# A change to a kernel

A Trainium2 kernel in raw Bass. Each change is traced through the code before it is run; then its result is given, and at the end why.

## The inputs

From the reference program:

~~~python
D_MODEL = 1024
BATCH = 1
SEQ = 512
DEPTH = 2
CHUNK = 64
N_MIXERS = 2
N_SSD_LAYERS = (DEPTH + 1) // 2
N_SWA_LAYERS = DEPTH // 2
EPS = 1e-6
D_FF = 4 * D_MODEL
SSD_HEAD_DIM = 64
SSD_INNER = (3 * D_MODEL) // 2
SSD_HEADS = SSD_INNER // SSD_HEAD_DIM
SSD_GROUPS = 4
SSD_STATE = 128
SSD_CONV = 4
SSD_GN = SSD_GROUPS * SSD_STATE
SSD_CONV_DIM = SSD_INNER + 2 * SSD_GN
SSD_IN = SSD_INNER + SSD_CONV_DIM + SSD_HEADS
SWA_HEAD_DIM = 64
SWA_Q_HEADS = D_MODEL // SWA_HEAD_DIM
SWA_KV_HEADS = 4
SWA_WINDOW = 128
SWA_WINDOW_CHUNKS = SWA_WINDOW // CHUNK
SWA_Q_WIDTH = SWA_Q_HEADS * SWA_HEAD_DIM
SWA_KV_WIDTH = SWA_KV_HEADS * SWA_HEAD_DIM
SWA_IN = SWA_Q_WIDTH + 2 * SWA_KV_WIDTH
MEM_TOKENS = 256
MEM_HEADS = 4
MEM_HEAD_DIM = 128
MEM_WIDTH = MEM_HEADS * MEM_HEAD_DIM
REL_BUCKETS = 32
REL_MAX_DIST = 128
kernel_name = "hybrid_ssd_swa_sink_memxattn_trunk"
~~~

The reference program's inputs, by name, type and shape:

~~~text
x: float32 [1, 512, 1024]
mem: float32 [1, 256, 1024]
ssd_w_in: float32 [1, 1024, 4632]
ssd_conv_w: float32 [1, 4, 2560]
ssd_conv_b: float32 [1, 2560]
ssd_dt_bias: float32 [1, 24]
ssd_A_log: float32 [1, 24]
ssd_D: float32 [1, 24]
ssd_gate_norm: float32 [1, 1536]
ssd_w_out: float32 [1, 2048, 1024]
swa_w_in: float32 [1, 1024, 2048]
swa_sinks: float32 [1, 16]
swa_w_out: float32 [1, 1536, 1024]
rel_bias: float32 [32, 16]
mem_norm: float32 [2, 1024]
w_mem_kv: float32 [2, 1024, 1024]
norm_mix_pre: float32 [2, 1024]
norm_mix_post: float32 [2, 1024]
norm_mlp_pre: float32 [2, 1024]
norm_mlp_post: float32 [2, 1024]
w_up: float32 [2, 1024, 4096]
w_down: float32 [2, 4096, 1024]
~~~

## The kernel

This version passes the check below. Parts that the changes do not touch are left out, as marked.

~~~python
import math
from contextlib import ExitStack
import numpy as np
import concourse.bass as bass
from concourse import mybir
F32 = mybir.dt.float32
F32R = mybir.dt.float32r
ALU = mybir.AluOpType
ACT = mybir.ActivationFunctionType
AX = mybir.AxisListType
P = 128
T, D, FF, M = 512, 1024, 4096, 256
KT, NT, MT = D // P, T // P, M // P
EPS = 1e-6
HD, SH, SG, SR = 64, 24, 4, 6
SI = SH * HD
XBC = SI + 2 * SG * P
TAPS = 4
C_DT, C_QM0 = SI + XBC, SI + XBC + SH
QH, KVH, CH = 16, 4, 64
NCH = T // CH
MH = 4
NBUCKET, REL = 32, 192
LOOK = 3
B_MEM, N_MEM = 0, 0
B_Q0, N_Q0 = 4, 4
B_Z, N_Z, G_Z = 5, 5, 3
B_X, N_X, G_X = 8, 8, 5
B_W0, N_W0 = 13, 13
B_F0, N_F0 = 17, 15
B_KV, N_KV = 33, 27
B_QA, N_QA = 34, 28
B_Q1, N_Q1 = 35, 29
B_QB, N_QB = 36, 30
B_W1, N_W1 = 37, 31
B_F1, N_F1 = 40, 33
N_PANELS = 4 * (B_F1 + 16)
ARENA = 211968
POOL = 83456
# ... lines 40 to 42 left out
def bucket_onehot():
    rel = np.arange(-127, 65)
    n = np.abs(rel)
    f = np.float32
    large = 8 + (np.log(np.maximum(n, 1).astype(f) / f(8)) / f(math.log(16)) * f(8)).astype(np.int32)
    bucket = np.where(rel > 0, 16, 0) + np.where(n < 8, n, np.minimum(large, 15))
    return (np.arange(NBUCKET)[:, None] == bucket[None, :]).astype(f)
def build(nc, a, out):
    ctx = ExitStack()
    with ctx:
        def sem(name):
            return ctx.enter_context(nc.semaphore(name))
        base = (nc.sbuf_base + 31) // 32 * 32
        ctx.enter_context(nc.sbuf_tensor("arena", [P, ARENA // 4], F32))
        pool = base + POOL
        at = [base]
        def put(name, shape, dt=F32, off=None):
            size = int(np.prod(shape[1:])) * 4
            where = at[0] if off is None else pool + int(off * 1024)
            assert where + size <= base + ARENA, name
            if off is None:
                at[0] += (size + 31) // 32 * 32
            return nc.alloc_sbuf_tensor_at(name, shape, dt, offset=where)
# ... lines 66 to 74 left out
        after = put("after", [P, P])
# ... lines 76 to 103 left out
        sz_t = sz[:, :, :, :].rearrange("p t a n -> p t (a n)")
        xbcT = put("xbcT", [P, G_X, 4, T], F32, 24)
        xbc_t = xbcT[:, :, :, :].rearrange("p j b t -> p (j b) t")
        qmT0 = put("qmT0", [P, MH, T], F32, 24)
        mp0 = [put(f"mp0{i}", [P, 2, M], F32, 32 + 2 * i) for i in range(2)]
# ... lines 109 to 111 left out
        xpad = [put(f"xpad{i}", [P, TAPS - 1 + T], F32, 84 + 2.03125 * i) for i in range(2)]
        conv = [put(f"conv{i}", [P, T], F32, 88.0625 + 2 * i) for i in range(2)]
        tanh = [put(f"tanh{i}", [P, T], F32, 80 + 2 * i) for i in range(2)]
        dtw = put("dtw", [P, KT, SH], F32, 85)
        dthi = put("dthi", [P, KT, SH], F32R, 86)
# ... lines 117 to 137 left out
        hidhi = put("hidhi", [P, 4, 4, T], F32R, 24)
        hidlo = put("hidlo", [P, 4, 4, T], F32R, 56)
        kT = put("kT", [CH, KVH, T], F32, 0)
        V = put("V", [P, NT, KVH * CH], F32, 8)
        V2 = put("V2", [P, NT, KVH * CH], F32, 12)
        qmT1 = put("qmT1", [P, MH, T], F32, 16)
        y1hi = put("y1hi", [P, 8, T], F32R, 24)
        y1lo = put("y1lo", [P, 8, T], F32R, 40)
        qT = put("qT", [CH, QH // 2, NCH, 2, CH], F32, 56)
        mp1 = [put(f"mp1{i}", [P, 2, M], F32, 108 + 2 * i) for i in range(2)]
        ymhi1 = put("ymhi1", [P, MH, T], F32R, 92)
        ymlo1 = put("ymlo1", [P, MH, T], F32R, 100)
        pT = [nc.alloc_sbuf_tensor_at(f"pT{i}", [P, 4, 2, CH], F32, offset=kv_at + 8192 + 2048 * i)
              for i in range(2)]
        mpT1 = [put(f"mpT1{i}", [P, MT, T], F32, 116 + 4 * i) for i in range(2)]
        bias = nc.alloc_sbuf_tensor_at("bias", [P, 8, P], F32, offset=kv_at)
        satt = nc.alloc_sbuf_tensor_at("satt", [P, 6, 64], F32, offset=small_at)
        sc = [nc.alloc_sbuf_tensor_at("sc0", [P, 4, P], F32, offset=small_at + 2048),
              put("sc1", [P, 4, P], F32, 90)]
        o_tok = put("o_tok", [P, NT, D], F32, 24)
        g_mem, g_mix_pre, g_mix_post, g_mlp_pre, g_mlp_post = (
            [par[:, 16 * j + 8 * i:16 * j + 8 * i + 8] for i in range(2)] for j in range(5))
        g_gate = par[:, 80:92]
        conv_w = par[:, 92:172].rearrange("p (w j b) -> p w j b", w=TAPS, b=4)
        conv_b = par[:, 172:192].rearrange("p (j b) -> p j b", b=4)
        G = [ctx.enter_context(nc.psum_tensor(f"G{i}", [P, 512], F32)) for i in range(4)]
        X = [ctx.enter_context(nc.psum_tensor(f"X{i}", [P, 512], F32)) for i in range(4)]
        Ybank, Obank, Sbank = [X[2], G[1]], [X[3], G[2]], G[0]
        raw_in = [sem(f"raw_in{i}") for i in range(2)]
        hi_done, lo_done = sem("hi_done"), sem("lo_done")
        panel_done = sem("panel_done")
        out_ready = sem("out_ready")
        bank_free = [sem(f"bank_free{i}") for i in range(4)]
        mem_in, x_in, par_in, dtw_in, bc_in = (
            sem(n) for n in ("mem_in", "x_in", "par_in", "dtw_in", "bc_in"))
        rel_in, sink_in, bias_in = sem("rel_in"), sem("sink_in"), sem("bias_in")
        consts = sem("consts")
        dve_step, pool_step = sem("dve_step"), sem("pool_step")
        eps_done = sem("eps_done")
        par_tr, par_done = sem("par_tr"), sem("par_done")
        rel_mm, rel_sb, rel_out = sem("rel_mm"), sem("rel_sb"), sem("rel_out")
        tr_ready = sem("tr_ready")
        h_ready = sem("h_ready")
        sq_ready, sq_used = sem("sq_ready"), sem("sq_used")
        hsq_ready, hsq_added = sem("hsq_ready"), sem("hsq_added")
        cmean_ready, croot_ready, diag_ready, rrow_ready = (
            sem(n) for n in ("cmean_ready", "croot_ready", "diag_ready", "rrow_ready"))
        rstd_ready = sem("rstd_ready")
        root_ready = sem("root_ready")
        u_ready, uhi_ready, ulo_ready = sem("u_ready"), sem("uhi_ready"), sem("ulo_ready")
        psq_ready, psq_added = sem("psq_ready"), sem("psq_added")
        xbc_step = sem("xbc_step")
        z_tanh, conv_step, conv_ready, x_tanh, xbc_done = (
            sem(n) for n in ("z_tanh", "conv_step", "conv_ready", "x_tanh", "xbc_done"))
        dthi_done, dtlo_done, dt_mm, dt_copied, dt_tr = (
            sem(n) for n in ("dthi_done", "dtlo_done", "dt_mm", "dt_copied", "dt_tr"))
        dt_act, dt_dve = sem("dt_act"), sem("dt_dve")
        cs_mm, cs_exp = sem("cs_mm"), sem("cs_exp")
        s_tr, s_xread, s_bread, s_cb, s_cbm = (
            sem(n) for n in ("s_tr", "s_xread", "s_bread", "s_cb", "s_cbm"))
        s_in, s_seg, s_exp, s_m = sem("s_in"), sem("s_seg"), sem("s_exp"), sem("s_m")
        s_xdec, s_st, s_state, s_decayed = (
            sem(n) for n in ("s_xdec", "s_st", "s_state", "s_decayed"))
        s_off, s_y, s_yread, s_gated, s_gsq = (
            sem(n) for n in ("s_off", "s_y", "s_yread", "s_gated", "s_gsq"))
        gate_root, gate_done = sem("gate_root"), sem("gate_done")
        y_tr, y_hi, y_lo = sem("y_tr"), sem("y_hi"), sem("y_lo")
        ma_s, ma_neg, ma_exp, ma_p, ma_tr, ma_pT, ma_o, ma_hi, ma_lo = (
            sem(n) for n in ("ma_s", "ma_neg", "ma_exp", "ma_p", "ma_tr", "ma_pT", "ma_o", "ma_hi", "ma_lo"))
        hidsq_done, hhi_done, hid_done = sem("hidsq_done"), sem("hhi_done"), sem("hid_done")
        v2_done = sem("v2_done")
        a_s, a_sb, a_neg, a_exp, a_p, a_tr, a_pT, a_o, a_hi, a_lo = (
            sem(n) for n in ("a_s", "a_sb", "a_neg", "a_exp", "a_p", "a_tr", "a_pT", "a_o", "a_hi", "a_lo"))
        o_tr, o_sent = sem("o_tr"), sem("o_sent")
        o_copied = [sem(f"o_copied{i}") for i in range(2)]
        skew = nc.dram_tensor("bias_rows", (QH, CH * REL), F32, kind="Internal").ap()
        def group_ready(eng, n, p_end, b):
            if b < 3:
                eng.wait_ge(out_ready, 3 * n + b + 1)
            else:
                eng.wait_ge(panel_done, p_end)
        block = ctx.enter_context(nc.Block())
        @block.sync
        def _(sp):
            def load(src, blk, q):
                if not (isinstance(blk, int) and 4 * blk + q < 2):
                    sp.wait_ge(lo_done, 4 * blk + q - 1)
                sp.dma_start(raw[q % 2][:, :, :], src).then_inc(raw_in[q % 2], 16)
            def view(w, c0, groups):
                return w[:, c0:c0 + 512 * groups].rearrange("(q k p) (j n) -> q j p k n", k=2, p=P, n=512)
            sp.dma_start(mem_tok[:, :, :], a["mem"][0].rearrange("(t p) d -> p t d", p=P)).then_inc(mem_in, 16)
            v = [view(a["w_mem_kv"][i], 0, 2) for i in range(2)]
            for q in range(2):
                load(v[0][q, 0], B_MEM, q)
            sp.dma_start(x_tok[:, :, :], a["x"][0].rearrange("(t p) d -> p t d", p=P)).then_inc(x_in, 16)
            for n in range(4):
                for q in range(4):
                    if 4 * n + q >= 2:
                        load(v[n // 2][q, n % 2], B_MEM + n, q)
            v = view(a["ssd_w_in"][0], C_QM0, 1)
            for q in range(4):
                load(v[q, 0], B_Q0, q)
            v = view(a["ssd_w_in"][0], 0, G_Z)
            with sp.Fori(0, G_Z) as j:
                for q in range(4):
                    load(v[q, j], B_Z + j, q)
            v = view(a["ssd_w_in"][0], SI, G_X)
            with sp.Fori(0, G_X) as j:
                for q in range(4):
                    load(v[q, j], B_X + j, q)
            v = view(a["ssd_w_out"][0], 0, 2)
            with sp.Fori(0, 2) as j:
                for q in range(8):
                    load(v[q, j], B_W0 + 2 * j + q // 4, q % 4)
            def mlp(i, blk):
                up = view(a["w_up"][i], 0, 8)
                down = a["w_down"][i].rearrange("(f q k p) (j n) -> f q j p k n", f=2, q=8, k=2, n=512)
                for f in range(2):
                    with sp.Fori(0, 4) as j:
                        for q in range(4):
                            load(up[q, 4 * f + j], blk + 8 * f + j, q)
                    with sp.Fori(0, 2) as j:
                        for q in range(8):
                            load(down[f, q, j], blk + 8 * f + 4 + 2 * j + q // 4, q % 4)
            mlp(0, B_F0)
            v = view(a["swa_w_in"][0], QH * CH, 1)
            for q in range(4):
                load(v[q, 0], B_KV, q)
            for blk, c0 in ((B_QA, 0), (B_Q1, (QH + 2 * KVH) * CH), (B_QB, 512)):
                v = view(a["swa_w_in"][0], c0, 1)
                for q in range(4):
                    load(v[q, 0], blk, q)
            v = view(a["swa_w_out"][0], 0, 2)
            for n in range(12):
                load(v[n % 6, n // 6], B_W1 + n // 4, n % 4)
            mlp(1, B_F1)
            o = out[0].rearrange("(t p) d -> p t d", p=P)
            for x in range(KT // 2):
                cols = slice(2 * P * x, 2 * P * x + 2 * P)
                for half in range(2):
                    sp.wait_ge(o_copied[half], x + 1)
                sp.dma_start(o[:, :, cols], o_tok[:, :, cols]).then_inc(o_sent, 16)
            sp.wait_ge(o_sent, 16 * (KT // 2))
        @block.gpsimd
        def _(ps):
            ps.memset(ident[:, :], 0.0).then_inc(pool_step, 1)
            ps.memset(upper[:, :], 1.0).then_inc(pool_step, 1)
            ps.memset(after[:, :], 1.0).then_inc(pool_step, 1)
            ps.wait_ge(pool_step, 3)
            ps.affine_select(out=ident[:, :], in_=ident[:, :], compare_op=ALU.not_equal, fill=1.0,
                             base=0, pattern=[[-1, P]], channel_multiplier=1).then_inc(consts, 1)
            ps.memset(mean[:, :], 1.0 / D).then_inc(consts, 1)
            ps.affine_select(out=upper[:, :], in_=upper[:, :], compare_op=ALU.is_ge, fill=0.0,
                             base=0, pattern=[[1, P]], channel_multiplier=-1).then_inc(consts, 1)
            ps.affine_select(out=after[:, :], in_=after[:, :], compare_op=ALU.is_gt, fill=0.0,
                             base=0, pattern=[[-1, P]], channel_multiplier=1).then_inc(consts, 1)
            ps.memset(ones[:, :], 1.0).then_inc(consts, 1)
            ps.wait_ge(rel_out, 16)
            with ps.Fori(0, G_X) as j:
                for b in range(4):
                    ps.wait_ge(x_tanh, 4 * j + b + 1)
                    ps.tensor_tensor(xbcT[:, j, b, :], tanh[b % 2][:, :], conv[b % 2][:, :],
                                     ALU.mult).then_inc(xbc_step, 1)
                    ps.wait_ge(xbc_step, 4 * j + b + 1)
                    ps.tensor_tensor(xbcT[:, j, b, :], xbcT[:, j, b, :], conv[b % 2][:, :],
                                     ALU.add).then_inc(xbc_done, 1)
            ps.wait_ge(consts, 5)
            ps.wait_ge(dt_dve, 12)
            ps.wait_ge(cs_exp, 1)
            dA, aft, tot = (small[:, r, :].rearrange("p (t h) -> p t h", t=NT) for r in (R_DA, R_AFT, R_TOT))
            def decay(u):
                c, g = divmod(u, SG)
                gh = slice(SR * g, SR * g + SR)
                ps.wait_ge(s_state, u - SG + 1)
                ps.wait_ge(s_off, u - SG + 1)
                ps.tensor_tensor(state[:, gh, :], state[:, gh, :],
                                 tot[:, c, gh].unsqueeze(2).to_broadcast([P, SR, HD]),
                                 ALU.mult).then_inc(s_decayed, 1)
            for c in range(NT):
                for g in range(SG):
                    u = SG * c + g
                    for r in range(2):
                        h0 = SR * g + 3 * r
                        if u >= 1:
                            ps.wait_ge(s_seg, 2 * u + r - 1)
                        ps.tensor_tensor(seg_in[r][:, :, :], upper[:, :].unsqueeze(1).to_broadcast([P, 3, P]),
                                         dA[:, c, h0:h0 + 3].unsqueeze(2).to_broadcast([P, 3, P]),
                                         ALU.mult).then_inc(s_in, 1)
                    if SG < u <= SG * (NT - 1):
                        decay(u - 1)
                    if c == NT - 1:
                        continue
                    gh = slice(SR * g, SR * g + SR)
                    ps.wait_ge(s_xread, 6 * (c + 1))
                    if u >= 2:
                        ps.wait_ge(s_st, u - 1)
                    ps.tensor_tensor(Xdec[u % 2][:, :, :], Xdt[:, gh, :],
                                     aft[:, c, gh].unsqueeze(2).to_broadcast([P, SR, HD]),
                                     ALU.mult).then_inc(s_xdec, 1)
            def add_squares(m):
                for k in range(1, KT):
                    ps.wait_ge(hsq_ready, 8 * (m - 2) + k + 1)
                    if k >= 2:
                        ps.wait_ge(hsq_added, 7 * (m - 2) + k - 1)
                    ps.tensor_tensor(sqsum[:, :], sqsum[:, :], sq[k % 2][:, :], ALU.add).then_inc(hsq_added, 1)
            add_squares(2)
            add_squares(3)
            for b in (2, 3):
                ps.wait_ge(bank_free[b], N_KV + 1)
            ps.tensor_copy(V2[0:CH, :, :], V[0:CH, :, :]).then_inc(v2_done, 1)
            ps.tensor_copy(V2[CH:P, 1:NT, :], V[CH:P, 0:NT - 1, :]).then_inc(v2_done, 1)
            add_squares(4)
        @block.scalar
        def _(act):
            rows = (("mem_norm", 0, 16), ("norm_mix_pre", 16, 16), ("norm_mix_post", 32, 16),
                    ("norm_mlp_pre", 48, 16), ("norm_mlp_post", 64, 16), ("ssd_gate_norm", 80, 12))
            for name, r0, n in rows:
# ... lines 355 to 367 left out
            def hi(blk, q):
                if isinstance(blk, int) and 4 * blk + q >= N_PANELS:
                    return
                act.wait_ge(raw_in[q % 2], 32 * blk + 16 * (q // 2) + 16)
                if not (isinstance(blk, int) and blk == 0):
                    act.wait_ge(panel_done, 4 * blk + q - 3)
                act.activation(whi[q][:, :, :], raw[q % 2][:, :, :], ACT.Copy).then_inc(hi_done, 1)
            def ahead(blk, qs=range(4)):
                for q in qs:
                    hi(blk + (q + LOOK) // 4, (q + LOOK) % 4)
            def squares(m, src, bufs):
                cols = src.shape[2]
                for k in range(KT):
                    act.wait_ge(h_ready, 8 * m + k + 1)
                    if k >= 2:
                        act.wait_ge(sq_used, S0[m] + k - 1)
                    act.activation(bufs[k % 2][:, 0:cols], src[:, k, :], ACT.Square).then_inc(sq_ready, 1)
            def root(m, dst):
                act.wait_ge(sq_used, S0[m] + KT)
                act.activation(dst, X[0][:, 0:dst.shape[1]], ACT.Sqrt, bias=eps[:, 0:1]).then_inc(root_ready, 1)
            def u_hi(c0, dst, bufs):
                for k in range(KT):
                    act.wait_ge(u_ready, c0 + k + 1)
                    act.activation(dst[:, k, :], bufs[k % 2][:, 0:dst.shape[2]], ACT.Copy).then_inc(uhi_ready, 1)
            def root_column(n):
                act.wait_ge(cmean_ready, n + 1)
                act.activation(rcol[:, 0, :], X[0][:, 0:NT], ACT.Sqrt, bias=eps[:, 0:1]).then_inc(croot_ready, 1)
            def root_row(m):
                root_column(2 * m - 3)
                act.wait_ge(rrow_ready, 2 * m - 2)
                act.activation(rstd[:, :], X[1][:, :], ACT.Copy).then_inc(rstd_ready, 1)
            def pre_norm(m, gain):
                for k in range(KT):
                    act.wait_ge(h_ready, 8 * m + k + 1)
                    act.activation(uhi[:, k, :], hT[:, k, :], ACT.Copy, scale=gain[:, k:k + 1]).then_inc(uhi_ready, 1)
                    if k == 0:
                        act.wait_ge(cmean_ready, 2 * m - 3)
                        dst = sqsum
                    else:
                        if k >= 3:
                            act.wait_ge(hsq_added, 7 * (m - 2) + k - 2)
                        dst = sq[k % 2]
                    act.activation(dst[:, :], hT[:, k, :], ACT.Square).then_inc(hsq_ready, 1)
            def mem_copy(i, j):
                n = 2 * i + j
                for b in range(4):
                    group_ready(act, N_MEM + n, 4 * (B_MEM + n) + 4, b)
                    dst = memKT[i][:, b, :] if j == 0 else memV[i][:, b // 2, M * (b % 2):M * (b % 2) + M]
                    act.activation(dst, G[b][:, 0:M], ACT.Copy).then_inc(bank_free[b], 1)
# ... lines 417 to 422 left out
            act.dma_start(skew.rearrange("h (q r) -> h q r", r=REL),
                          rel_t[:, :].unsqueeze(1).to_broadcast([QH, CH, REL])).then_inc(rel_out, 16)
            squares(0, memT, sq0)
            hi(0, 2)
# ... lines 427 to 442 left out
            def memory_exp(i, mp, B, n):
                act.wait_ge(ma_neg, 8 * i + n + 1)
                if n >= 2:
                    act.wait_ge(ma_tr, 8 * i + n - 1)
                for t in range(2):
                    j = 2 * n + t
                    act.activation(mp[n % 2][:, t, :], B[n % 2][:, M * t:M * t + M], ACT.Exp,
                                   bias=msum[:, 1, j:j + 1], accum_out=msum[:, 2, j:j + 1]).then_inc(ma_exp, 1)
            def memory_step(i, mp, mpT, yh, B, n):
                h, tp = divmod(n, 2)
                act.wait_ge(ma_tr, 8 * i + n + 1)
                act.activation(mpT[h % 2][:, :, 256 * tp:256 * tp + 256],
                               B[2][:, :].rearrange("p (m n) -> p m n", m=MT), ACT.Copy).then_inc(ma_pT, 1)
                if n + 1 < 2 * MH:
                    memory_exp(i, mp, B, n + 1)
                if tp == 0 and h >= 1:
                    memory_out(i, yh, B, h - 1)
            def memory_out(i, yh, B, h):
                act.wait_ge(ma_o, 4 * i + h + 1)
                act.activation(yh[:, h, :], B[3][:, :], ACT.Copy).then_inc(ma_hi, 1)
# ... lines 463 to 466 left out
            for j in range(G_Z):
# ... lines 468 to 485 left out
                for b in range(4):
                    group_ready(act, N_Z + j, 4 * (B_Z + j) + 4, b)
                    if b >= 2 or j >= 1:
                        act.wait_ge(bank_free[(b + 2) % 4], N_Z + j + b // 2)
                    act.activation(tanh[b % 2][:, :], G[b][:, :], ACT.Tanh, scale=0.5).then_inc(z_tanh, 1)
            with act.Fori(0, G_X) as j:
                ahead(B_X + j)
                def x_copy(b):
                    group_ready(act, N_X + j, 4 * (B_X + j) + 4, b)
                    act.activation(xpad[b % 2][:, TAPS - 1:], G[b][:, :], ACT.Copy)
                    act.wait_ge(xbc_done, 4 * j + b + 1)
                    act.activation(conv[b % 2][:, :], G[b][:, :], ACT.Identity, scale=conv_w[:, TAPS - 1, j, b:b + 1],
                                   bias=conv_b[:, j, b:b + 1]).then_inc(bank_free[b], 1)
                def x_tanh_of(b):
                    act.wait_ge(conv_ready, 4 * j + b + 1)
                    act.activation(tanh[b % 2][:, :], conv[b % 2][:, :], ACT.Tanh).then_inc(x_tanh, 1)
                x_copy(0)
                x_copy(1)
# ... lines 504 to 511 left out
            def gate_square(u):
                c, g = divmod(u, SG)
                act.wait_ge(s_gated, u + 1)
                act.activation(ysq[:, :], sz_t[:, c, 384 * g:384 * g + 384], ACT.Square,
                               accum_out=gsum[:, 0, u:u + 1]).then_inc(s_gsq, 1)
# ... lines 517 to 538 left out
            act.activation(gsum[:, 1, :], gsum[:, 0, :], ACT.Sqrt, bias=eps[:, 0:1],
                           scale=SG / SI).then_inc(gate_root, 1)
            act.wait_ge(rel_out, 16)
            rowsv = skew[:, CH - 1:CH - 1 + CH * (REL - 1)].rearrange("(r s) (q n) -> s q r n", s=2, n=REL - 1)
            for s in range(2):
# ... lines 544 to 547 left out
            def post_square(m, k, buf, src):
                if k >= 2:
                    act.wait_ge(psq_added, 8 * m + k - 1)
                act.activation(buf, src, ACT.Square).then_inc(psq_ready, 1)
            def out_proj(n0, blk, pan, m):
                act.activation(eps[:, 4:5], eps[:, 0:1], ACT.Sqrt)
                for j in range(2):
                    for q in range(pan):
                        x = pan * j + q
                        ahead(blk + x // 4, (x % 4,))
                    for b in range(4):
                        group_ready(act, n0 + j, 4 * blk + pan * (j + 1), b)
                        act.activation(outT[:, j, b, :], G[b][:, :], ACT.Copy).then_inc(bank_free[b], 1)
                        act.wait_ge(bank_free[b], n0 + j + 1)
                        post_square(m, 4 * j + b, sq[b % 2][:, :], outT[:, j, b, :])
            def mlp(i, n0, blk):
# ... lines 564 to 570 left out
                    def square(b):
                        act.wait_ge(bank_free[b], n0 + 6 * f + j + 1)
                        act.activation(sq[b % 2][:, :], ub[b % 2][:, :], ACT.Square).then_inc(hidsq_done, 1)
                    def hid_hi(b):
                        act.wait_ge(hidsq_done, c + b + 1)
                        act.activation(hidhi[:, j, b, :], sq[b % 2][:, :], ACT.Copy).then_inc(hhi_done, 1)
# ... lines 577 to 584 left out
                for f in range(2):
                    with act.Fori(1 - f, 4) as j:
                        up(f, j)
                    for j in range(2):
# ... lines 589 to 615 left out
            def w_exp(u):
                w = P if u % NCH else CH
                act.wait_ge(a_neg, u + 1)
                act.activation(satt[:, 2, 4 * u:4 * u + 4], satt[:, 4, 4 * u:4 * u + 4], ACT.Exp).then_inc(a_exp, 1)
                for r in range(4):
                    act.activation(sc[u % 2][:, r, 0:w], sc[u % 2][:, r, 0:w], ACT.Exp,
                                   bias=satt[:, 1, 4 * u + r:4 * u + r + 1],
                                   accum_out=satt[:, 3, 4 * u + r:4 * u + r + 1]).then_inc(a_exp, 1)
            def w_out(u):
                hf, c = divmod(u, NCH)
                act.wait_ge(a_o, u + 1)
                act.activation(y1hi[:, 4 * hf:4 * hf + 4, CH * c:CH * c + CH],
                               X[3][:, 0:256].rearrange("p (r q) -> p r q", r=4), ACT.Copy).then_inc(a_hi, 1)
            def w_step(u):
                w = P if u % NCH else CH
                act.wait_ge(a_tr, u + 1)
                act.activation(pT[u % 2][0:w, :, :, :],
                               X[2][0:w, :].rearrange("p (r s q) -> p r s q", r=4, s=2), ACT.Copy).then_inc(a_pT, 1)
                if u + 1 < 2 * NCH:
                    w_exp(u + 1)
                if u >= 1:
                    w_out(u - 1)
# ... lines 638 to 662 left out
        def _(dve):
            steps = [0]
            def link(ins):
                steps[0] += 1
                ins.then_inc(dve_step, 1)
                dve.wait_ge(dve_step, steps[0])
            def lo(blk, q):
                if isinstance(blk, int) and 4 * blk + q >= N_PANELS:
                    return
                dve.wait_ge(hi_done, 4 * blk + q + 1)
                dve.tensor_tensor(wlo[q][:, :, :], raw[q % 2][:, :, :], whi[q][:, :, :].bitcast(F32),
                                  ALU.subtract).then_inc(lo_done, 1)
            def ahead(blk, qs=range(4)):
                for q in qs:
                    lo(blk + (q + LOOK) // 4, (q + LOOK) % 4)
            def u_tiles(c0, src, gain, rt, bufs, hi_t, lo_t):
                def u_lo(k):
                    dve.wait_ge(uhi_ready, c0 + k + 1)
                    dve.tensor_tensor(lo_t[:, k, :], bufs[k % 2][:, 0:cols], hi_t[:, k, :].bitcast(F32),
                                      ALU.subtract).then_inc(ulo_ready, 1)
# ... lines 683 to 691 left out
            def post_add(m, k):
                dve.wait_ge(psq_ready, 8 * m + k + 1)
                if k == 0:
                    dve.tensor_copy(sqsum[:, :], sq[0][:, :]).then_inc(psq_added, 1)
                else:
                    dve.wait_ge(psq_added, 8 * m + k)
                    dve.tensor_tensor(sqsum[:, :], sqsum[:, :], sq[k % 2][:, :], ALU.add).then_inc(psq_added, 1)
            def root_diagonal(n):
                dve.wait_ge(croot_ready, n + 1)
                link(dve.reciprocal(rcol[:, 1, :], rcol[:, 0, :]))
                dve.tensor_tensor(ub[1][:, :].rearrange("p (t n) -> p t n", t=NT),
                                  ident[:, :].unsqueeze(1).to_broadcast([P, NT, P]),
                                  rcol[:, 1, :].unsqueeze(2).to_broadcast([P, NT, P]), ALU.mult).then_inc(diag_ready, 1)
            def post_norm(m, gain, gain_pre=None, blk=None):
                def u_lo(k):
                    dve.wait_ge(uhi_ready, U0[m + 2] + k + 1)
                    dve.scalar_tensor_tensor(out=ulo[:, k, :], in0=hT[:, k, :], scalar=gain_pre[:, k:k + 1],
                                             in1=uhi[:, k, :].bitcast(F32), op0=ALU.mult,
                                             op1=ALU.subtract).then_inc(ulo_ready, 1)
# ... lines 711 to 714 left out
                for k in range(KT):
# ... lines 716 to 720 left out
                    dve.wait_ge(dve_step, steps[0])
                    dve.tensor_tensor(hT[:, k, :], hT[:, k, :], ub[k % 2][:, :], ALU.add).then_inc(h_ready, 1)
                if gain_pre is not None:
                    u_lo(KT - 1)
            def pre_root(m):
                dve.wait_ge(h_ready, 8 * m + 8)
                root_diagonal(2 * m - 3)
# ... lines 728 to 755 left out
            def dt_link(ins):
                n_dt[0] += 1
                ins.then_inc(dt_dve, 1)
                dve.wait_ge(dt_dve, n_dt[0])
            def row(r):
                return small[:, r, :]
            def by_tile(r):
                return small[:, r, :].rearrange("p (t h) -> p t h", t=NT)
            def head_row(v, n=NT):
                return v.unsqueeze(1).to_broadcast([P, n, SH])
            def softplus():
                dve.wait_ge(dt_tr, 1)
                dve.wait_ge(bc_in, 48)
                dt_link(dve.tensor_tensor(by_tile(R_RAW), X[1][:, 0:NT * SH].rearrange("p (t h) -> p t h", t=NT),
                                          head_row(bcast[:, 0, :]), ALU.add))
                dt_link(dve.scalar_tensor_tensor(out=row(R_ABS), in0=row(R_RAW), scalar=-1.0, in1=row(R_RAW),
                                                 op0=ALU.mult, op1=ALU.max))
                dve.wait_ge(dt_act, 2)
                dt_link(dve.tensor_scalar(row(R_1E), row(R_E), 1.0, None, ALU.add))
                dt_link(dve.tensor_scalar(row(R_E1), row(R_1E), 1.0, None, ALU.subtract))
                dt_link(dve.scalar_tensor_tensor(out=row(R_T), in0=row(R_E1), scalar=0.0, in1=row(R_E),
                                                 op0=ALU.is_equal, op1=ALU.mult))
                dt_link(dve.tensor_scalar(row(R_E1), row(R_E1), 1e-30, None, ALU.max))
                dt_link(dve.reciprocal(row(R_Q), row(R_E1)))
                dt_link(dve.tensor_tensor(row(R_Q), row(R_Q), row(R_E), ALU.mult))
                dve.wait_ge(dt_act, 3)
                dt_link(dve.tensor_tensor(row(R_Q), row(R_Q), row(R_LN), ALU.mult))
                dt_link(dve.tensor_tensor(row(R_Q), row(R_Q), row(R_T), ALU.add))
                dt_link(dve.scalar_tensor_tensor(out=row(R_DT), in0=row(R_RAW), scalar=0.0, in1=row(R_Q),
                                                 op0=ALU.max, op1=ALU.add))
                dt_link(dve.scalar_tensor_tensor(out=by_tile(R_DA), in0=by_tile(R_DT), scalar=-1.0,
                                                 in1=head_row(small[:, R_A, 0:SH]), op0=ALU.mult, op1=ALU.mult))
            def maxima(i, B, n):
                j = 2 * n
                dve.wait_ge(ma_s, 8 * i + n + 1)
                link(dve.tensor_reduce(msum[:, 0, j:j + 2], B[n % 2][:, :].rearrange("p (t n) -> p t n", t=2),
                                       AX.X, ALU.max))
                dve.tensor_scalar(msum[:, 1, j:j + 2], msum[:, 0, j:j + 2], -1.0, None, ALU.mult).then_inc(ma_neg, 1)
            def memory_lo(i, yh, yl, B, h):
                dve.wait_ge(ma_hi, 4 * i + h + 1)
                dve.tensor_tensor(yl[:, h, :], B[3][:, :], yh[:, h, :].bitcast(F32), ALU.subtract).then_inc(ma_lo, 1)
            def memory_step(i, mp, yh, yl, B, n):
                h, tp = divmod(n, 2)
                j = 2 * n
                dve.wait_ge(ma_exp, 16 * i + 2 * n + 2)
                link(dve.reciprocal(msum[:, 3, j:j + 2], msum[:, 2, j:j + 2]))
                dve.tensor_tensor(mp[tp][:, :, :], mp[tp][:, :, :],
                                  msum[:, 3, j:j + 2].unsqueeze(2).to_broadcast([P, 2, M]), ALU.mult).then_inc(ma_p, 1)
                if n + 1 < 2 * MH:
                    maxima(i, B, n + 1)
                if tp == 0 and h >= 1:
                    memory_lo(i, yh, yl, B, h - 1)
            ahead(B_Q0)
            for j in range(G_Z):
                for q in range(4):
                    ahead(B_Z + j, (q,))
                    n = 4 * j + q - 2
                    if n == -2:
                        softplus()
                    elif n == -1:
                        maxima(0, X, 0)
                    elif n < 2 * MH:
                        memory_step(0, mp0, ymhi0, ymlo0, X, n)
                    elif n == 2 * MH:
                        memory_lo(0, ymhi0, ymlo0, X, MH - 1)
                for b in range(4):
                    dve.wait_ge(z_tanh, 4 * j + b + 1)
                    dve.scalar_tensor_tensor(out=sz[:, b, j, :], in0=tanh[b % 2][:, :], scalar=1.0,
                                             in1=G[b][:, :], op0=ALU.add, op1=ALU.mult).then_inc(bank_free[b], 1)
            for i in range(2):
                dve.memset(xpad[i][:, 0:TAPS - 1], 0.0).then_inc(xbc_done, 1)
            dve.wait_ge(xbc_done, 2)
            with dve.Fori(0, G_X) as j:
                ahead(B_X + j)
                for b in range(4):
                    dve.wait_ge(bank_free[b], N_X + j + 1)
                    c, x = conv[b % 2][:, :], xpad[b % 2]
                    for n, w in enumerate((2, 1, 0)):
                        if n > 0:
                            dve.wait_ge(conv_step, 8 * j + 2 * b + n)
                        dve.scalar_tensor_tensor(out=c, in0=x[:, w:w + T], scalar=conv_w[:, w, j, b:b + 1], in1=c,
                                                 op0=ALU.mult, op1=ALU.add).then_inc(conv_ready if w == 0 else conv_step, 1)
            cs, dt = by_tile(R_CS), by_tile(R_DT)
            def masked(u):
                g = u % SG
                for r in range(2):
                    dve.wait_ge(s_exp, 2 * u + r + 1)
                    if u >= 1:
                        dve.wait_ge(s_y, u)
                    dve.tensor_tensor(Mseg[r][:, :, :], Eseg[r][:, :, :],
                                      CBm[:, g:g + 1, :].to_broadcast([P, 3, P]), ALU.mult).then_inc(s_m, 1)
            def finish(u):
                c, g = divmod(u, SG)
                gh = slice(SR * g, SR * g + SR)
                if c > 0:
                    dve.wait_ge(s_off, u - SG + 1)
                    dve.tensor_tensor(yoff[:, :, :], Obank[g % 2][:, 0:384].rearrange("p (h d) -> p h d", d=HD),
                                      cs[:, c, gh].unsqueeze(2).to_broadcast([P, SR, HD]), ALU.mult)
                dve.wait_ge(s_y, u + 1)
                dve.tensor_tensor(yacc[:, gh, :], Ybank[g % 2][:, 0:384].rearrange("p (h d) -> p h d", d=HD),
                                  yacc[:, gh, :], ALU.add).then_inc(s_yread, 1)
                dve.wait_ge(s_yread, u + 1)
                if c > 0:
                    link(dve.tensor_tensor(yacc[:, gh, :], yacc[:, gh, :], yoff[:, :, :], ALU.add))
                zv = sz_t[:, c, 384 * g:384 * g + 384]
                dve.scalar_tensor_tensor(out=zv, in0=yacc[:, gh, :].rearrange("p h d -> p (h d)"), scalar=0.5,
                                         in1=zv, op0=ALU.mult, op1=ALU.mult).then_inc(s_gated, 1)
                if c < NT - 1:
                    dve.wait_ge(s_st, u + 1)
                    new = Sbank[:, 0:384].rearrange("p (h d) -> p h d", d=HD)
                    if c == 0:
                        dve.tensor_copy(state[:, gh, :], new).then_inc(s_state, 1)
                    else:
                        dve.wait_ge(s_decayed, u - SG + 1)
                        dve.tensor_tensor(state[:, gh, :], new, state[:, gh, :], ALU.add).then_inc(s_state, 1)
            dve.wait_ge(cs_exp, 1)
            for c in range(NT):
                if c > 0:
                    dve.wait_ge(s_y, SG * c)
                    dve.wait_ge(s_xdec, SG * c)
                    dve.wait_ge(s_gated, SG * c)
                for j in range(3):
                    dve.wait_ge(s_tr, 4 * c + j + 1)
                    hs = slice(8 * j, 8 * j + 8)
                    xv = G[j][:, :].rearrange("p (h d) -> p h d", d=HD)
                    dve.tensor_tensor(Xdt[:, hs, :], xv, dt[:, c, hs].unsqueeze(2).to_broadcast([P, 8, HD]),
                                      ALU.mult).then_inc(s_xread, 1)
                    dve.tensor_tensor(yacc[:, hs, :], xv, bcast[:, 2, hs].unsqueeze(2).to_broadcast([P, 8, HD]),
                                      ALU.mult).then_inc(s_xread, 1)
                dve.wait_ge(s_xread, 6 * (c + 1))
                dve.wait_ge(s_cb, c + 1)
                dve.tensor_tensor(CBm[:, :, :], G[3][:, :].rearrange("p (g l) -> p g l", g=SG),
                                  upper[:, :].unsqueeze(1).to_broadcast([P, SG, P]), ALU.mult).then_inc(s_cbm, 1)
                dve.wait_ge(s_cbm, c + 1)
# ... lines 890 to 905 left out
            def out_proj(blk, pan, m):
                for j in range(2):
                    for q in range(pan):
                        x = pan * j + q
                        ahead(blk + x // 4, (x % 4,))
                    for b in range(4):
                        post_add(m, 4 * j + b)
            def mlp(i, n0, blk):
# ... lines 914 to 921 left out
                    def relu(b):
                        group_ready(dve, n0 + 6 * f + j, 4 * (blk + 8 * f + j) + 4, b)
                        dve.scalar_tensor_tensor(out=ub[b % 2][:, :], in0=G[b][:, :], scalar=0.0,
                                                 in1=rstd[:, :], op0=ALU.max, op1=ALU.mult).then_inc(bank_free[b], 1)
                    def hid_lo(b):
                        dve.wait_ge(hhi_done, c + b + 1)
                        dve.tensor_tensor(hidlo[:, j, b, :], sq[b % 2][:, :], hidhi[:, j, b, :].bitcast(F32),
                                          ALU.subtract).then_inc(hid_done, 1)
# ... lines 930 to 937 left out
                for f in range(2):
                    with dve.Fori(1 - f, 4) as j:
                        up(f, j)
                    for j in range(2):
# ... lines 942 to 944 left out
                        if f == 1:
                            for b in range(4):
                                group_ready(dve, n, 4 * b0 + 8, b)
                                dve.wait_ge(bank_free[b], n0 + 5 + j)
                                dve.tensor_tensor(outT[:, j, b, :], G[b][:, :], outT[:, j, b, :],
                                                  ALU.add).then_inc(bank_free[b], 1)
                                if b >= 1:
                                    post_add(2 * i + 1, 4 * j + b - 1)
# ... lines 953 to 967 left out
            def queries(n, blk, j):
                for b in range(4):
                    group_ready(dve, n, 4 * blk + 4, b)
                    for s in range(2):
                        half = slice(CH * s, CH * s + CH)
                        tt = dve.tensor_tensor(qT[:, 4 * j + b, :, s, :],
                                               G[b][half, :].rearrange("p (c q) -> p c q", q=CH),
                                               rstd[half, :].rearrange("p (c q) -> p c q", q=CH), ALU.mult)
                    tt.then_inc(bank_free[b], 1)
# ... lines 977 to 984 left out
            def w_scores(u):
# ... lines 986 to 993 left out
                for to, n, frm in parts:
                    last = dve.scalar_tensor_tensor(out=sc[u % 2][:, :, to:to + n], in0=s[:, :, to:to + n],
                                                    scalar=float(CH) ** -0.5, in1=bias[:, heads, frm:frm + n],
                                                    op0=ALU.mult, op1=ALU.add)
                last.then_inc(a_sb, 1)
                dve.wait_ge(a_sb, u + 1)
                link(dve.tensor_reduce(satt[:, 0, cols], sc[u % 2][:, :, 0:w], AX.X, ALU.max))
                link(dve.scalar_tensor_tensor(out=satt[:, 1, cols], in0=satt[:, 0, cols], scalar=-1.0,
                                              in1=sinkb[:, 1, heads], op0=ALU.mult, op1=ALU.min))
                dve.tensor_tensor(satt[:, 4, cols], satt[:, 1, cols], sinkb[:, 0, heads], ALU.add).then_inc(a_neg, 1)
            def w_norm(u):
                w = P if u % NCH else CH
                cols = slice(4 * u, 4 * u + 4)
                dve.wait_ge(a_exp, 5 * u + 5)
                link(dve.tensor_tensor(satt[:, 5, cols], satt[:, 2, cols], satt[:, 3, cols], ALU.add))
                link(dve.reciprocal(satt[:, 5, cols], satt[:, 5, cols]))
                dve.tensor_tensor(sc[u % 2][:, :, 0:w], sc[u % 2][:, :, 0:w],
                                  satt[:, 5, cols].unsqueeze(2).to_broadcast([P, 4, w]), ALU.mult).then_inc(a_p, 1)
            def w_lo(u):
                hf, c = divmod(u, NCH)
                where = (slice(None), slice(4 * hf, 4 * hf + 4), slice(CH * c, CH * c + CH))
                dve.wait_ge(a_hi, u + 1)
                dve.tensor_tensor(y1lo[where], X[3][:, 0:256].rearrange("p (r q) -> p r q", r=4),
                                  y1hi[where].bitcast(F32), ALU.subtract).then_inc(a_lo, 1)
            def w_step(u):
                w_norm(u)
                if u + 1 < 2 * NCH:
                    w_scores(u + 1)
                if u >= 1:
                    w_lo(u - 1)
# ... lines 1024 to 1051 left out
        def _(pe):
# ... lines 1053 to 1073 left out
            def weights_still(x_of):
                def form(b, s, k, kt):
                    xh, xl = x_of(kt)
                    cols = slice(P * b, P * b + P)
                    o = G[b][:, 0:xh.shape[1]]
                    return [(o, whi[s][:, k, cols], xh, True), (o, whi[s][:, k, cols], xl, False),
                            (o, wlo[s][:, k, cols], xh, False)]
                return form
            def x_still(hi_t, lo_t):
                def form(b, s, k, kt):
                    rows = slice(P * b, P * b + P)
                    return [(G[b][:, :], hi_t[:, kt, rows], whi[s][:, k, :], True),
                            (G[b][:, :], lo_t[:, kt, rows], whi[s][:, k, :], False),
                            (G[b][:, :], hi_t[:, kt, rows], wlo[s][:, k, :], False)]
                return form
            def x_still_mem(hi_t, lo_t):
                def form(b, s, k, kt):
                    rows, cols = slice(P * (b // 2), P * (b // 2) + P), slice(M * (b % 2), M * (b % 2) + M)
                    o = G[b][:, 0:M]
                    return [(o, hi_t[:, kt, rows], whi[s][:, k, cols], True),
                            (o, lo_t[:, kt, rows], whi[s][:, k, cols], False),
                            (o, hi_t[:, kt, rows], wlo[s][:, k, cols], False)]
                return form
            def keys_values(b, s, k, kt):
                if b < 2:
                    return weights_still(u_of)(b, s, k, kt)
                todo = []
                for t in range(2):
                    rows = slice(P * (2 * b - 4 + t), P * (2 * b - 4 + t) + P)
                    o = G[b][:, 256 * t:256 * t + 256]
                    todo += [(o, uhi[:, kt, rows], whi[s][:, k, 256:], t == 0),
                             (o, ulo[:, kt, rows], whi[s][:, k, 256:], False),
                             (o, uhi[:, kt, rows], wlo[s][:, k, 256:], False)]
                return todo
            def u_of(kt):
                return uhi[:, kt, :], ulo[:, kt, :]
            def u_wait(c0):
                return lambda kt: pe.wait_ge(ulo_ready, c0 + kt + 1)
            def mean_square(m, src, cols):
                if m > 0:
                    pe.wait_ge(root_ready, m)
                for k in range(KT):
                    pe.wait_ge(sq_ready, S0[m] + k + 1)
                    pe.matmul(X[0][:, 0:cols], mean[:, :], src[k % 2][:, 0:cols],
                              start=(k == 0), stop=(k == KT - 1)).then_inc(sq_used, 1)
            def mean_column(n):
                for t in range(NT):
                    mm = pe.matmul(X[0][:, t:t + 1], sqsum[:, P * t:P * t + P], mean[:, 0:1], start=True, stop=True)
                mm.then_inc(cmean_ready, 1)
            def root_row(n):
                pe.wait_ge(diag_ready, n + 1)
                pe.matmul(X[1][:, :], ones[:, :], ub[1][:, :], start=True, stop=True).then_inc(rrow_ready, 1)
            def post_mean(m):
                pe.wait_ge(psq_added, 8 * m + 8)
                mean_column(2 * m)
                if m % 2:
                    pe.wait_ge(rstd_ready, m)
                root_row(2 * m)
            def pre_mean(m):
                def after_bank(q, b):
                    if (q, b) == (2, 1):
                        pe.wait_ge(hsq_added, 7 * (m - 1))
                        mean_column(2 * m - 3)
                    if (q, b) == (3, 0):
                        pe.wait_ge(h_ready, 8 * m + 8)
                        root_row(2 * m - 3)
                return after_bank
# ... lines 1141 to 1168 left out
            def memory_scores(i, q, B, n):
                h, tp = divmod(n, 2)
                if n >= 2:
                    pe.wait_ge(ma_exp, 16 * i + 2 * n - 2)
                for t in range(2):
                    rows = slice(P * (2 * tp + t), P * (2 * tp + t) + P)
                    mm = pe.matmul(B[tp][:, M * t:M * t + M], q[:, h, rows], memKT[i][:, h, :],
                                   start=True, stop=True)
                mm.then_inc(ma_s, 1)
            def memory_values(i, mpT, B, h):
                pe.wait_ge(ma_pT, 8 * i + 2 * h + 2)
                if 4 * i + h >= 1:
                    pe.wait_ge(ma_lo, 4 * i + h)
                for mt in range(MT):
                    mm = pe.matmul(B[3][:, :], memV[i][:, mt, P * h:P * h + P], mpT[h % 2][:, mt, :],
                                   start=(mt == 0), stop=(mt == MT - 1))
                mm.then_inc(ma_o, 1)
# ... lines 1186 to 1226 left out
            for j in range(G_Z):
                gemm(N_Z + j, B_Z + j, 4, x_still(uhi, ulo), u_wait(U0[1]), after_bank=z_behind(j))
            with pe.Fori(0, G_X) as j:
                gemm(N_X + j, B_X + j, 4, weights_still(u_of), u_wait(U0[1]))
            pe.wait_ge(consts, 5)
# ... lines 1232 to 1235 left out
            def segments(u):
                for r in range(2):
                    pe.wait_ge(s_in, 2 * u + r + 1)
                    if u >= 1:
                        pe.wait_ge(s_exp, 2 * u + r - 1)
                    pe.matmul(X[r][:, 0:384], after[:, :], seg_in[r][:, :, :].rearrange("p a n -> p (a n)"),
                              start=True, stop=True).then_inc(s_seg, 1)
            def unit(u):
# ... lines 1244 to 1264 left out
                mm.then_inc(s_y, 1)
            pe.wait_ge(xbc_done, 22)
            pe.wait_ge(cs_exp, 1)
            for c in range(NT):
                chunk = slice(P * c, P * c + P)
                for j in range(4):
                    if c == 0:
                        pe.wait_ge(bank_free[j], N_X + G_X)
                    elif j == 0:
                        pe.wait_ge(s_state, SG * c)
# ... lines 1275 to 1302 left out
            def y0_of(kt):
                if kt < 12:
                    return y0hi[:, kt, :], y0lo[:, kt, :]
                return ymhi0[:, kt - 12, :], ymlo0[:, kt - 12, :]
            def y0_wait(kt):
                if kt < 12:
                    pe.wait_ge(y_lo, kt + 1)
                else:
                    pe.wait_ge(ma_lo, kt - 11)
# ... lines 1312 to 1317 left out
            def mlp(i, n0, blk):
                def hid_of(kt):
                    return hidhi[:, kt // 4, kt % 4, :], hidlo[:, kt // 4, kt % 4, :]
                for f in range(2):
                    if f == 0:
                        gemm(n0, blk, 4, weights_still(u_of), u_wait(U0[2 * i + 2]), after_bank=pre_mean(2 * i + 2))
                    with pe.Fori(1 - f, 4) as j:
                        gemm(n0 + 6 * f + j, blk + 8 * f + j, 4, weights_still(u_of), u_wait(U0[2 * i + 2]))
                    with pe.Fori(0, 2) as j:
                        gemm(n0 + 6 * f + 4 + j, blk + 8 * f + 4 + 2 * j, 8, weights_still(hid_of),
                             lambda kt: pe.wait_ge(hid_done, 32 * i + 16 * f + kt + 1))
# ... lines 1329 to 1363 left out
            def w_transposes(u):
                w = P if u % NCH else CH
                pe.wait_ge(a_p, u + 1)
                if u >= 1:
                    pe.wait_ge(a_pT, u)
                for r in range(4):
                    tr = pe.transpose(X[2][0:w, P * r:P * r + P], sc[u % 2][:, r, 0:w], ident[:, :])
                tr.then_inc(a_tr, 1)
# ... lines 1372 to 1405 left out
            def y1_of(kt):
                if kt < 8:
                    return y1hi[:, kt, :], y1lo[:, kt, :]
                return ymhi1[:, kt - 8, :], ymlo1[:, kt - 8, :]
            def y1_wait(kt):
                if kt < 8:
                    pe.wait_ge(a_lo, 2 * NCH)
                else:
                    pe.wait_ge(ma_lo, 4 + kt - 7)
# ... lines 1415 to 1426 left out
_INS = ["x", "mem", "ssd_w_in", "ssd_conv_w", "ssd_conv_b", "ssd_dt_bias", "ssd_A_log", "ssd_D",
        "ssd_gate_norm", "ssd_w_out", "swa_w_in", "swa_sinks", "swa_w_out", "rel_bias", "mem_norm",
        "w_mem_kv", "norm_mix_pre", "norm_mix_post", "norm_mlp_pre", "norm_mlp_post", "w_up", "w_down"]
def kernel(**inputs):
    import concourse.bacc as bacc
    from concourse.bass_utils import run_bass_kernel_spmd
    nc = bacc.Bacc("TRN2", target_bir_lowering=False, num_devices=1)
# ... lines 1434 to 1436 left out
    aps = {name: nc.dram_tensor(f"in_{name}", v.shape, mybir.dt.from_np(v.dtype), kind="ExternalInput").ap()
           for name, v in given.items()}
    out = nc.dram_tensor("out", (1, T, D), F32, kind="ExternalOutput").ap()
# ... lines 1440 to 1443 left out
~~~

## The check

Each version is built for the chip and then run in the instruction-level simulator with its race detector on. The run must end, and the outputs must be finite and agree with the reference within bounds. A version can fail by a data race, a semaphore race, a deadlock, NaN or inf, wrong values, a read of memory that it has not written, or a refusal by the build. The simulator fills memory that was never written with NaN and refuses most reads of bytes that still belong to an earlier tile. The race detector takes semaphore waits and drains, with what follows from them, as order. Queue order serves between TensorE's matmuls and transposes, except in the row-tile case below; on another engine it does not order a compute instruction's write after an earlier compute instruction's read, whatever the distance. It also counts as data races, when nothing orders them, two engines on one PSUM bank and 32-partition quadrant, reads included; two matmuls from different row tiles of one tiling mode into one bank and quadrant; and two Pool instructions in which different Q7 cores both read or both write the same 16 partitions, the cores being counted from each operand's start partition. A wait on an engine's compute instruction covers its earlier compute instructions. Most reads of SBUF or PSUM bytes last written under another tensor's name are refused, padding included.

## Change 1, to the kernel above

~~~diff
--- before.py
+++ after.py
@@ -186,7 +186,6 @@
         root_ready = sem("root_ready")
         u_ready, uhi_ready, ulo_ready = sem("u_ready"), sem("uhi_ready"), sem("ulo_ready")
         psq_ready, psq_added = sem("psq_ready"), sem("psq_added")
-        xbc_step = sem("xbc_step")
         z_tanh, conv_step, conv_ready, x_tanh, xbc_done = (
             sem(n) for n in ("z_tanh", "conv_step", "conv_ready", "x_tanh", "xbc_done"))
         dthi_done, dtlo_done, dt_mm, dt_copied, dt_tr = (
@@ -292,15 +291,6 @@
             ps.affine_select(out=after[:, :], in_=after[:, :], compare_op=ALU.is_gt, fill=0.0,
                              base=0, pattern=[[-1, P]], channel_multiplier=1).then_inc(consts, 1)
             ps.memset(ones[:, :], 1.0).then_inc(consts, 1)
-            ps.wait_ge(rel_out, 16)
-            with ps.Fori(0, G_X) as j:
-                for b in range(4):
-                    ps.wait_ge(x_tanh, 4 * j + b + 1)
-                    ps.tensor_tensor(xbcT[:, j, b, :], tanh[b % 2][:, :], conv[b % 2][:, :],
-                                     ALU.mult).then_inc(xbc_step, 1)
-                    ps.wait_ge(xbc_step, 4 * j + b + 1)
-                    ps.tensor_tensor(xbcT[:, j, b, :], xbcT[:, j, b, :], conv[b % 2][:, :],
-                                     ALU.add).then_inc(xbc_done, 1)
             ps.wait_ge(consts, 5)
             ps.wait_ge(dt_dve, 12)
             ps.wait_ge(cs_exp, 1)
@@ -827,7 +817,7 @@
             dve.wait_ge(xbc_done, 2)
             with dve.Fori(0, G_X) as j:
                 ahead(B_X + j)
-                for b in range(4):
+                def convolve(b):
                     dve.wait_ge(bank_free[b], N_X + j + 1)
                     c, x = conv[b % 2][:, :], xpad[b % 2]
                     for n, w in enumerate((2, 1, 0)):
@@ -835,6 +825,15 @@
                             dve.wait_ge(conv_step, 8 * j + 2 * b + n)
                         dve.scalar_tensor_tensor(out=c, in0=x[:, w:w + T], scalar=conv_w[:, w, j, b:b + 1], in1=c,
                                                  op0=ALU.mult, op1=ALU.add).then_inc(conv_ready if w == 0 else conv_step, 1)
+                def silu(b):
+                    dve.wait_ge(x_tanh, 4 * j + b + 1)
+                    dve.scalar_tensor_tensor(out=xbcT[:, j, b, :], in0=tanh[b % 2][:, :], scalar=1.0,
+                                             in1=conv[b % 2][:, :], op0=ALU.add, op1=ALU.mult).then_inc(xbc_done, 1)
+                convolve(0)
+                for b in range(1, 4):
+                    convolve(b)
+                    silu(b - 1)
+                silu(3)
             cs, dt = by_tile(R_CS), by_tile(R_DT)
             def masked(u):
                 g = u % SG
~~~

### Trace

1. Hunks in order. Hunk 1 deletes the semaphore `xbc_step`. Hunk 2 deletes from Pool `ps.wait_ge(rel_out, 16)` and the `Fori` that waited on `x_tanh`, read `tanh` and `conv`, wrote `xbcT` twice per block and incremented `xbc_step` and `xbc_done`. Hunk 3 turns the DVE loop body into `convolve(b)`. Hunk 4 adds `silu(b)`, which waits on `x_tanh`, writes `xbcT[:, j, b, :]` and increments `xbc_done`, in the order convolve 0, convolve 1, silu 0, convolve 2, silu 1, convolve 3, silu 2, silu 3.

2. Arithmetic and legality. The old result was `tanh*conv` followed by `+ conv`; the new one is `(tanh + 1.0) * conv`, the same function. Each operand is an F32 SBUF tile [128, 512], with the immediate 1.0 as scalar. DVE takes two SBUF tensor inputs, and all of them start at partition 0, so the Trainium skill's VectorE hang rule about inputs in different quadrants is not met. No uses of `xbc_step` remain in the printed lines.

3. Counts. `xbc_done` receives 2 from the `xpad` memsets and 20 from `silu`, 22 in all, which is what `pe.wait_ge(xbc_done, 22)` asks for. All increments now come from DVE. With n = 4j+b, `x_copy` waits for n+1: at n=0 it needs 1 and at n=1 it needs 2, both from the memsets. At n=2 it needs 3, which is silu 0. At n=10 it needs 11, which means silu 0 to 8. At n=19 it needs 20, which means silu 0 to 17. The count means that silu n-2 is complete.

4. Does the interleaving deadlock? In the first trip DVE runs convolve 0 and convolve 1 on the banks that ACT frees in `x_copy(0)` and `x_copy(1)`, both printed ahead of the omitted part. Silu 0 then needs `x_tanh` 1, whose ACT instruction needs only `conv_ready` 1. Convolve 2 needs `bank_free[2]`, so `x_copy(2)`, which needs `xbc_done` 3; silu 0 stands ahead of convolve 2 on DVE. In a middle trip, n=10, convolve 10 needs silu 8, which was issued just after convolve 9. At the end, silu 19 needs `x_tanh` 20, which needs `conv_ready` 20 from convolve 19. ACT lines 504 to 511 are left out; if they keep the one-block stagger, the chain advances. Across trips, DVE's `ahead(B_X+j+1)` needs ACT's next `ahead`; ACT reaches it after its tanh instructions, which need only convolutions. No cycle shows.

5. `conv` and `tanh` reuse. `conv[b%2]` is rewritten by `x_copy(n)` after the `xbc_done` wait that covers silu n-2, its last reader. Convolve n rewrites it after `bank_free[b]`, which follows that same wait, so the DVE write after the earlier DVE read is ordered through ACT. `tanh[b%2]` is rewritten by `x_tanh_of(n)`, later on ACT than the same wait. Silu's read of `conv` follows convolve through `conv_ready`, ACT and `x_tanh`. This suspicion closes at `act.wait_ge(xbc_done, 4 * j + b + 1)`.

6. `xpad`. `x_copy(n)` writes it before waiting on `xbc_done`. Its reader, convolve n-2, is covered by `conv_ready` if `x_tanh_of(n-2)` is ahead of it on ACT; that ordering is in the omitted lines, and the change does not alter it.

7. `xbcT` spans pool KiB 24 to 64, above the old `qmT0` (24 to 32) and `mp0` (32 to 36). Can silu 0 hit memory still being read? The `qmT0` reads by PE are behind `ma_s`, which DVE waited on in `maxima`. The `mp0` transposes are behind `ma_tr`, which ACT waited on in its `memory_step` before `x_tanh`. Silu's `x_tanh` wait takes in both.

8. Waits that leave with the block on Pool. One is `x_tanh`, up to 20. Pool's next writes are `seg_in`, gated by `consts`, `dt_dve` 12 and `cs_exp` 1. The producer of `cs_exp` is not printed; PE's part preceding it comes after the X gemms, so it plausibly stands after the ACT X loop and covers its tanh work and the convolutions. It would not cover silu 19. The address of `seg_in` is omitted, so an overlap with `tanh` cannot be shown.

9. Another removed wait is `ps.wait_ge(rel_out, 16)`. Its increment comes from `act.dma_start(skew..., rel_t[:, :]...).then_inc(rel_out, 16)`, a DMA that reads SBUF `rel_t` and writes `skew`. ACT issues it before `squares(0, ...)`. Does any later ACT, DVE or PE event imply that it completed? The Trainium skill says that a DMA's data is known to be finished only once its semaphore has the full increment, and that engines' queues do not supply this. Issuing it from ACT therefore orders nothing about its reads, and `x_tanh` does not carry its completion.

10. What did that Pool wait guard? Pool never reads `skew` or `rel_t`. Its first writes after the wait were to `xbcT`, so the wait stood exactly at the takeover of pool memory by `xbcT`, which fits a write after the DMA's read of `rel_t`. The reader of `skew`, ACT, has its own wait much later, after `gate_root`. In the new code the first `xbcT` writer is DVE, whose printed gates are `x_tanh`, `conv_step`, `bank_free`, `hi_done` and `xbc_done`, none tied to `rel_out`. An earlier DVE or ACT wait on `rel_out` would have made the Pool wait redundant, since Pool's `x_tanh` wait would have inherited it.

11. The declaration of `rel_t` is left out, so the overlap is inferred from the placement of the wait. If `rel_t` lies instead under a later Pool buffer such as `seg_in`, that order is lost as well, because Pool has no replacement wait. If it overlaps neither, nor a buffer that ACT or DVE first writes behind `xbc_done`, the wait was surplus and nothing breaks. Long elapsed time between the DMA and silu 0 probably leaves the values right, but a detector that takes only semaphore waits and drains, with what follows from them, as order would still report it.

12. Weighing. Counts, function and buffer rotation hold, and a deadlock is not indicated. The likeliest first failure is a data race between the `rel_t` DMA read and the first `silu` writes into `xbcT`, with the omitted addresses as the main uncertainty; a lesser one is `seg_in` against silu 19's reads. The forecast is a data race. Should it pass, the riskiest new access is `silu`'s read of `conv`, closed by the `xbc_done` wait in `x_copy`.

Verdict before the run: it fails with a data race (chance of passing: 33 in 100).

### Result

The version failed with a data race.

~~~text
RaceCondition: Single-core race (core 0)
WRITE(xbcT_97) without proper synchronization with prior op READ(rel_t_95) that updates rel_out to 16, but this WRITE only waited on rel_out >= 0. The prior op is SDMA packets on HWDGE queue of Activation (qActDynamicHW) engines 0,1,2,3,4,5,6,7,8,9,10,11,12,13,14,15 (#15 on engine 0).
Prior Instruction I-1145 : ACT DMACopy wait:S[rel_sb]>=1 out=[dt.float32@bias_rows_set:[[192, 1024], [1, 1], [1, 192]]] in=[dt.float32@rel_t_95_set:[[192, 16], [0, 64], [1, 192]]] queue=qActDynamicHW mode=Copy oob_is_err=True cce_op=AluOpType.bypass single_packet=False ant_dge_precooked=False  update:S[rel_out]+=16
Current Instruction I-3560 : DVE TensorScalarPtr out=[dt.float32@xbcT_97_set:R[DVE_tmp_3558][[10240, 128], [1, 512]]] in=[dt.float32@tanh1_110_set:[[512, 128], [1, 512]], 1, dt.float32@conv1_108_set:[[512, 128], [1, 512]]] op0=AluOpType.add reverse0=False op1=AluOpType.mult reverse1=False apply_transpose=False is_tensor_scalar_addr=False is_scalar_tensor_tensor=True is_tensor_tensor_scan=False negate_second_output=False  update:S[xbc_done]++1
~~~

## Trying a fix

Steps 9 and 10 found it: I-1145 is the ACT DMA reading `rel_t_95`, I-3560 the DVE `silu` writing `xbcT_97` with `rel_out >= 0`. DVE needs the full 16 before its loop. Pool also lost its order before `seg_in` (steps 8 and 11); waiting for `xbc_done` 22 restores it.

~~~diff
--- before.py
+++ after.py
@@ -293,4 +293,5 @@
             ps.memset(ones[:, :], 1.0).then_inc(consts, 1)
             ps.wait_ge(consts, 5)
+            ps.wait_ge(xbc_done, 22)
             ps.wait_ge(dt_dve, 12)
             ps.wait_ge(cs_exp, 1)
@@ -816,4 +817,5 @@
                 dve.memset(xpad[i][:, 0:TAPS - 1], 0.0).then_inc(xbc_done, 1)
             dve.wait_ge(xbc_done, 2)
+            dve.wait_ge(rel_out, 16)
             with dve.Fori(0, G_X) as j:
                 ahead(B_X + j)
~~~

Every `silu` write now follows the DMA's completion. The 22 increments of `xbc_done` come from DVE, which needs nothing from Pool in that loop, so neither wait should deadlock. Through `xbc_done`, Pool inherits `rel_out` and the last reads of `tanh` and `conv`. What remains is an order that only the old Pool block supplied to a left-out tile; the printed chains through `x_tanh` and PE make that unlikely. Chance of passing: 86 in 100.

The patched version passed the check.

The run confirms that the two waits together pass; the patched version was not run on a chip. `dve.wait_ge(rel_out, 16)` cures the reported fault. The message asks for that wait only ahead of the `silu` write that it reports, so a place before the loop is enough but not required. `ps.wait_ge(xbc_done, 22)` adds order that the message does not ask for, and its need rests on the left-out address of `seg_in`. The work moved to DVE stays there.

## Why change 1 failed

The deciding rule is in the Trainium skill (DMA): only the full semaphore increment shows that a DMA is done, and being issued earlier does not put its read ahead of another engine's write. Before the change, Pool's deleted wait stood ahead of the first write to `xbcT`. The hazard is real on a chip too: an overwritten `rel_t` would corrupt the bias rows. The DMA is issued long before the first `silu`, so a chip would likely escape it in practice; not run.

The trace in hindsight. The forecast was right, and steps 9 and 10 decided it. Recounted: 2 + 20 = 22 for `xbc_done`; n=10 needs 11, so silu 0 to 8; `xbcT` takes 40 KiB, 24 to 64. The overlap in steps 10 and 11 was inferred from where the wait stood, since the placement of `rel_t` is not printed; the message settles it. Steps 4, 6, 7 and 8 leaned partly on left-out lines. The lesser doubt in step 8, `seg_in` against silu 19, is not shown to be a fault: the message does not name it, and the patched version orders the pair in any case.

To carry over. When a block of writes moves from one engine to another, list every wait removed with it, including one whose semaphore belongs to no tile that the block names, and ask which earlier accesses of the same bytes, a DMA's reads among them, only that wait had ordered.
